# A change to a kernel

A Trainium2 kernel in raw Bass. Each change is traced through the code before it is run; then its result is given, and at the end why.

## The inputs

From the reference program:

~~~python
D_MODEL = 1024
BATCH = 1
SEQ = 512
DEPTH = 1
GRID_W = 64
CTX_LEN = 256
N_HEADS = 8
N_KV_HEADS = 2
HEAD_DIM = 64
GQA_GROUP = N_HEADS // N_KV_HEADS
ATT_WIDTH = N_HEADS * HEAD_DIM
KV_WIDTH = N_KV_HEADS * HEAD_DIM
CONV_WIDTH = D_MODEL - ATT_WIDTH
CONV_GROUPS = 8
CONV_K = 3
WINDOW = 128
BLOCK = 128
ROPE_THETA = 10000.0
N_EXPERTS = 16
EC_CAPACITY_FACTOR = 2
D_EXPERT = 1024
EPS = 1e-6
IN_WIDTH = ATT_WIDTH + 2 * KV_WIDTH + 3 * CONV_WIDTH
SPLIT_POINTS = [ATT_WIDTH, ATT_WIDTH + KV_WIDTH, ATT_WIDTH + 2 * KV_WIDTH,
                ATT_WIDTH + 2 * KV_WIDTH + CONV_WIDTH, ATT_WIDTH + 2 * KV_WIDTH + 2 * CONV_WIDTH]
DEPTH_2 = 2
N_MIXERS = 2
N_POOL_LAYERS = (DEPTH_2 + 1) // 2
N_MLA_LAYERS = DEPTH_2 // 2
POOL_WINDOWS = (2, 4, 8, 16)
N_POOL_GROUPS = len(POOL_WINDOWS)
POOL_GROUP = D_MODEL // N_POOL_GROUPS
N_HEADS_2 = D_MODEL // 128
QK_NOPE = 128
QK_ROPE = 64
QK_HEAD = QK_NOPE + QK_ROPE
V_HEAD = 128
Q_LORA = 3 * D_MODEL // 4
Q_BLOCK = 128
def setup_inputs(seed=0):
    out = dict(first_inputs(seed))
    for name, value in second_inputs(seed + 1).items():
        if name != "x":
            out[name + "_2"] = value
    return out
def setup_inputs(seed=0):
    import zlib
    import numpy as np
    out = dict(_drawn_inputs(seed))
    spreads = {}
    factors = {'ctx': 3.254,
     'b_ada': 4.1,
     'sink': 8.0,
     'g_ffn': 2.806,
     'mla_q_norm_2': 8.0,
     'mla_kv_norm_2': 7.184,
     'mla_q_head_norm_2': 8.0,
     'mla_k_head_norm_2': 8.0}
    for name, (base, spread) in spreads.items():
        noise = np.random.default_rng([zlib.crc32(name.encode()), seed]).standard_normal(out[name].shape)
        drawn = base * np.exp(spread * noise) if base else spread * noise
        out[name] = __import__('jax').numpy.asarray(drawn.astype(out[name].dtype))
    for name, factor in factors.items():
        out[name] = (out[name] * factor).astype(out[name].dtype)
    return out
~~~

## The kernel

This version passes the check below. Parts that the changes do not touch are left out, as marked.

~~~python
from contextlib import ExitStack
import numpy as np
import concourse.bass as bass
from concourse import mybir
F32 = mybir.dt.float32
F32R = mybir.dt.float32r
I32 = mybir.dt.int32
ALU = mybir.AluOpType
ACT = mybir.ActivationFunctionType
AX_X = mybir.AxisListType.X
P = 128
T = 512
C = 256
D = 1024
KD = D // P
H, HD = 8, 64
NB = T // P
# ... lines 18 to 22 left out
MH, NOPE, ROPE = 8, 128, 64
# ... lines 24 to 27 left out
WIDE = HALF_KF * P
# ... lines 29 to 33 left out
COL, NCOLS = {}, 0
for _n, _k in _names:
    COL[_n] = (NCOLS, _k)
    NCOLS += _k
_tables = [("ident", P), ("turn", P), ("lower", H), ("one_row", 15), ("two_rows", 14), ("slot", SLOTS), ("inv_freq", 1), ("rcount", 15)]
TAB, NTAB = {}, 0
# ... lines 40 to 48 left out
    first, rest, before, low = [], [], [], []
# ... lines 50 to 59 left out
def shape_tables():
# ... lines 61 to 85 left out
    window = np.concatenate([zero, zero, ahead, zero, behind, zero, zero, zero, behind], 1).astype(np.float32)
# ... lines 87 to 90 left out
    rope = np.concatenate([np.tile(np.cos(ang).T, (4, 1)), np.tile(np.sin(ang).T, (4, 1))], 1).astype(np.float32)
# ... lines 92 to 96 left out
def build(nc, A, out):
    st = ExitStack()
    with st:
        def sem(name):
            return st.enter_context(nc.semaphore(name))
        base = 16512
        def place(name, shape, dt, at):
            return nc.alloc_sbuf_tensor_at(name, shape, dt, offset=base + at)
        def up(n):
            return (n + 31) // 32 * 32
        KB = 1024
        TILE = T * 4
        X0, HH, HL, G = 0, 16 * KB, 32 * KB, 48 * KB
        ST = G + KF * 2 * TILE
        WH = ST + STAGE * WIDE * 4
        WL = WH + 2 * WIDE * 4
        TM = WL + 2 * WIDE * 4
        CO = TM + 11 * TILE
        x = place("x", [P, KD, T], F32, X0)
        hH = place("hH", [P, KD, T], F32R, HH)
        hL = place("hL", [P, KD, T], F32R, HL)
# ... lines 118 to 121 left out
        rstd = place("rstd", [P, T], F32, TM + TILE)
        ssq = place("ssq", [P, T], F32, TM + 2 * TILE)
        sq = place("sq", [P, 2, T], F32, TM + 3 * TILE)
        hraw = place("hraw", [P, 2, T], F32, TM + 5 * TILE)
        sg = place("sg", [P, 2, T], F32, TM + 7 * TILE)
        gf = place("gf", [P, 2, T], F32, TM + 9 * TILE)
        cols = place("cols", [P, NCOLS], F32, CO)
        tabs = place("tabs", [P, NTAB], F32, CO + up(NCOLS * 4))
        c2 = CO + up(NCOLS * 4) + up(NTAB * 4)
        ones = place("ones", [P, P], F32, c2)
        eps = place("eps", [P, 1], F32, c2 + 512)
        mod = place("mod", [P, 64], F32, c2 + 544)
        gain1 = place("gain1", [P, 3 * KD], F32, c2 + 544 + 256)
        stat = place("stat", [P, 64], F32, c2 + 544 + 256 + 96)
        qstat = place("qstat", [P, 64], F32, c2 + 1152)
        assert base + c2 + 1152 + 256 <= 229368, base + c2 + 1408
        ctx = place("ctx", [P, KD, C], F32, G)
        cH = place("cH", [P, KD, C], F32R, G + 8 * KB)
        cL = place("cL", [P, KD, C], F32R, G + 16 * KB)
        PT = place("PT", [P, 2, 5, T], F32, G)
        adaw = place("adaw", [P, 4, 1024], F32, G + 24 * KB)
# ... lines 143 to 148 stand in the diff
        window_first = place("window_first", [P, C + 2 * P], F32, G + 54 * KB)
        vT = place("vT", [P, T + C], F32, G + 67 * KB)
        V = place("V", [P, 6, P], F32, G + 70 * KB)
        conv = place("conv", [P, 4, T], F32, G + 73 * KB)
        rope = place("rope", [P, 2, T], F32, G + 81 * KB)
        window = place("window", [P, C + 3 * P], F32, G + 85 * KB)
        catH, catL = hH, hL
        ring = place("ring", [P, 2 * RING, 1024], F32, G + 24 * KB)
        xt = place("xt", [P, NB, D], F32, G)
# ... lines 158 to 160 left out
        xs = place("xs", [P, D], F32, G + 16 * KB)
# ... lines 162 to 203 left out
        V2 = place("V2", [P, NB, D], F32, HL)
        prob2 = place("prob2", [P, 4, T], F32, TM + 7 * TILE)
        cmask = place("cmask", [P, T], F32, TM + 6 * TILE)
# ... lines 207 to 211 left out
        pb = [pair[i // 2][:, 512 * (i % 2):512 * (i % 2) + 512] for i in range(8)]
        def col(name, k=0):
            return cols[:, COL[name][0] + k:COL[name][0] + k + 1]
        def tab(name, n=None):
# ... lines 216 to 226 stand in the diff
        out_taken = sem("out_taken")
        sq_done, ssq_done, norm_summed = sem("sq_done"), sem("ssq_done"), sem("norm_summed")
        std_done, rstd_done = sem("std_done"), sem("rstd_done")
        x_normed, rstd_both = sem("x_normed"), sem("rstd_both")
        h_raw, h_hi, h_lo = sem("h_raw"), sem("h_hi"), sem("h_lo")
# ... lines 232 to 238 left out
        p_turned, pt_act, pt_fifth, pv_done = sem("p_turned"), sem("pt_act"), sem("pt_fifth"), sem("pv_done")
        kz_cleared, kz_ready, window_loaded = sem("kz_cleared"), sem("kz_ready"), sem("window_loaded")
        att_hi, att_lo = sem("att_hi"), sem("att_lo")
        logits_summed, wr_scaled, shift_summed, shift_copied = sem("logits_summed"), sem("wr_scaled"), sem("shift_summed"), sem("shift_copied")
# ... lines 243 to 261 left out
        W_IN, W_OUT, FFN1A = 0, 18, 26
# ... lines 263 to 283 left out
        T_MQ = T_MIN + 9
        T_MOUT = T_MQ + 12
        T_FFN2B = T_MOUT + KD
        NX, NCTX, NH2, NFIN, N1A, NMA, N2A, N1B, NMB, NKL, NQL, N2B = range(12)
        KT = [KD] * 9 + [KKV, KQ, KD]
        WID = [T, C] + [T] * 10
# ... lines 290 to 292 left out
        IS_SPLIT = [q not in (NH2, N1A) for q in range(12)]
        FOLDED = [q in (NH2, NFIN, N1A, NMA, N2A, N1B, NMB, NQL, N2B) for q in range(12)]
        RAW0 = [sum(k for r, k in enumerate(KT[:q]) if not FOLDED[r]) for q in range(12)]
        HI0 = [sum(k for r, k in enumerate(KT[:q]) if r not in (NH2, N1A)) for q in range(12)]
        LO0 = [sum(k for r, k in enumerate(KT[:q]) if IS_SPLIT[r]) for q in range(12)]
# ... lines 298 to 304 left out
        def bank(tile):
            return 2 * (tile % 2)
# ... lines 307 to 324 left out
        def shifted(n, it, by=4):
            return n if it is None else it * by + n
        S2 = (6, 7, 0, 1)
# ... lines 328 to 334 stand in the diff
        rstd_of[NCTX] = sg[:, 0, :]
        rstd_of[NKL] = rstd_q[:, :]
        rstd_of[NQL] = rstd_q[:, :]
        both_gains, final_squared = stat[:, 56:64], stat[:, 48:56]
        LAST = (PAIRS - 1) * 24
        kv_tiles = {n: [4, 5] + list(range(keys(n)[0] // P, keys(n)[1] // P)) for n in range(NB)}
# ... lines 341 to 343 left out
        def _(sp):
            sp.dma_start(cols[:, :], A["cols"]).then_inc(cols_loaded, 16)
            def ada(a):
                if 4 <= a < 20:
# ... lines 348 to 354 stand in the diff
                if n >= STAGE:
                    sp.wait_ge(strip_lo, shifted(n - STAGE + 1, it))
                sp.dma_start(stage[:, n % STAGE, 0:width[n]], src).then_inc(strip_landed[n % STAGE], 16)
            def ffn_tiles(n0, f, it):
                for j in range(2):
                    g = j if it is None else it * 2 + j
                    strip(n0 + 2 * j, A["gate"][f][g], it)
                    strip(n0 + 2 * j + 1, A["up"][f][g], it)
            def ffn(n0, f, start=0):
                down = A["down"][f]
                with sp.Fori(start, KF // 2) as i:
                    ffn_tiles(n0, f, i)
                d0 = n0 + 2 * KF
                with sp.Fori(0, KD // 2) as i:
# ... lines 369 to 405 stand in the diff
            for d in range(8, RING):
                experts(d, 0)
            with sp.Fori(0, PAIRS - 1) as i:
                for d in range(24):
                    sp.wait_ge(exp_used, i * 24 + (d + 1))
                    experts((d + RING) % 24, i + (d + RING) // 24)
            for d in range(8):
                sp.wait_ge(exp_used, LAST + d + 1)
                experts(d + RING, PAIRS - 1)
            for d in range(4):
                sp.wait_ge(exp_used, LAST + RING + d + 1)
                sp.dma_start(ring[:, 2 * d:2 * d + 2, :], A["experts"][PAIRS - 1, 20 + d].rearrange("p (e f) -> p e f", e=2)).then_inc(exp_landed[d], 16)
# ... lines 418 to 459 left out
        def _(act):
            def hi(n, it=None):
                if n >= N_STRIPS:
                    return
                landed = 16 * (n // STAGE + 1)
                act.wait_ge(strip_landed[n % STAGE], shifted(landed, it, 16))
                if FFN1A <= n < FFN1A + 2:
                    act.wait_ge(exp_used, LAST + 18)
                elif FFN1A + 2 <= n < FFN1A + 4 and it is None:
                    act.wait_ge(strip_used, FFN1A)
                elif n >= 2:
                    act.wait_ge(strip_used, shifted(n - 1, it))
                act.activation(halves(n)[0], stage[:, n % STAGE, 0:width[n]], ACT.Copy).then_inc(strip_hi, 1)
# ... lines 473 to 476 left out
            def root(q, features, at=6):
                act.wait_ge(norm_summed, q + 1)
                act.wait_ge(ones_set, 2)
                if q:
                    act.wait_ge(rstd_done, q)
                act.activation(std[:, 0:WID[q]], pb[at][:, 0:WID[q]], ACT.Sqrt, bias=eps[:, 0:1], scale=1.0 / features)\
                   .then_inc(std_done, 1)
            def norm_hi(q, dst, shift=None):
                for k in range(KT[q]):
                    act.wait_ge(h_raw, RAW0[q] + k + 1)
                    src = hraw[:, (RAW0[q] + k) % 2, 0:WID[q]]
                    if shift is None:
                        ins = act.activation(dst[:, k, :], src, ACT.Copy)
                    else:
                        ins = act.activation(dst[:, k, :], src, ACT.Identity, bias=mod[:, shift + k:shift + k + 1])
                    ins.then_inc(h_hi, 1)
            def prepare(q, k, src, gain, it=None):
# ... lines 494 to 497 left out
                scale = cols[:, a + k:a + k + 1] if it is None else cols[:, bass.ds(it * 2 + (a + k), 1)]
                dst = (nH if q == NQL else hH)[:, g, :]
                act.activation(dst, src[:, g, :], ACT.Copy, scale=scale).then_inc(h_hi, 1)
            def ffn(n0, t0, f, q):
                def inner(tile, it):
# ... lines 503 to 505 left out
                    dst = gH[:, tile, :] if it is None else gH[:, it * 2 + tile, :]
# ... lines 507 to 526 left out
                def added(m, it):
# ... lines 528 to 530 left out
                    else:
                        act.wait_ge(ssq_done, shifted(SS0[q1] + m, it, 2) if m or it is not None else SS0[q1])
                        src = x[:, m, :] if it is None else x[:, it * 2 + m, :]
                        act.activation(sq[:, (SQ0[q1] + m) % 2, :], src, ACT.Square).then_inc(sq_done, 1)
                def down(e, it):
                    hi(d0 + e + 2, it)
                    hi(d0 + e + 3, it)
                    if q1 < 12:
                        added(e // 2, it)
                    hi(d0 + e + 4, it)
                    hi(d0 + e + 5, it)
                    if q1 < 12:
                        added(e // 2 + 1, it)
                with act.Fori(0, KD // 2 - 1) as i:
                    down(0, i)
# ... lines 546 to 570 stand in the diff
                act.activation(catH[:, 4 + k, :], conv[:, k, :], ACT.Copy).then_inc(cat_hi, 1)
            def att_exp(u):
                lo_, hi_ = keys(UNITS[u][0])
                act.wait_ge(bias_ready, u + 1)
                p = prob[:, u % 4, 0:C + hi_ - lo_ + 1]
                act.activation(p, p, ACT.Exp, bias=stat[:, 16 + u % 4:17 + u % 4], scale=SCALE1,
                               accum_out=stat[:, 20 + u % 4:21 + u % 4]).then_inc(exp_done, 1)
            def att_turned(u):
                n, a, j = UNITS[u]
                act.wait_ge(p_turned, u + 1)
                if n and a == j == 0:
                    act.wait_ge(pv_done, n)
                if len(kv_tiles[n]) == 5:
                    act.activation(PT[:, j, 4, a * P:(a + 1) * P], pb[5][:, 0:P], ACT.Copy).then_inc(pt_fifth, 1)
                act.activation(PT[:, j, 0:4, a * P:(a + 1) * P],
                               pb[4 + 2 * (u % 2)][:, :].rearrange("p (k q) -> p k q", k=4), ACT.Copy).then_inc(pt_act, 1)
# ... lines 587 to 800 left out
        def _(pe):
            def three(ps, lhs, rhs, first, last):
                (lh, ll), (rh, rl) = lhs, rhs
                pe.matmul(ps, lh, rh, start=first, stop=False)
                pe.matmul(ps, lh, rl, start=False, stop=False)
                return pe.matmul(ps, ll, rh, start=False, stop=last)
            def weights(n, c, w=P):
                high, low = halves(n)
                return high[:, c:c + w], low[:, c:c + w]
            def norm_sum(q, at=6):
                pe.wait_ge(ssq_done, SS0[q] + KT[q] + 1)
                if q:
                    pe.wait_ge(std_done, q)
                else:
                    pe.wait_ge(ones_set, 2)
                pe.matmul(pb[at][:, 0:WID[q]], ones[:, :], ssq[:, 0:WID[q]], start=True, stop=True).then_inc(norm_summed, 1)
            def whole(n, tile, kt, high, low, lows_of=None, heads_of=None):
                pe.wait_ge(strip_lo, n + 1)
                pe.wait_ge(out_taken, tile - 1)
                for k in range(kt):
                    if lows_of is not None:
                        pe.wait_ge(h_lo, lows_of + k + 1)
                    if heads_of is not None:
                        pe.wait_ge(att_lo, heads_of + k + 1)
                    mm = three(pb[bank(tile)][:, :], weights(n, k * P), (high[:, k, :], low[:, k, :]), k == 0, k == kt - 1)
                mm.then_inc(strip_used, 1)
            def mod_sum(b):
                pe.wait_ge(ada_added, 8 * (b - 1))
                pe.wait_ge(mod_ready, b)
                for m in range(KD):
                    mm = pe.matmul(pb[7][:, 8 * b + m:8 * b + m + 1], acc[:, b % 2, m * P:(m + 1) * P], ones[:, 0:1], start=True, stop=True)
# ... lines 832 to 874 stand in the diff
                        mm = pe.transpose(pb[4 + i // 4][:, (i % 4) * P:(i % 4 + 1) * P], vT[:, i * P:(i + 1) * P], tab("ident"))
                        if i in (3, 5):
                            mm.then_inc(v_turned, 1)
            def att_scores(u):
                n, a, j = UNITS[u]
                lo_, hi_ = keys(n)
                if u < 2:
                    pe.wait_ge(out_taken, 18)
                    pe.wait_ge(rope_done, 5)
                    pe.wait_ge(kz_cleared, 2)
                else:
                    pe.wait_ge(masked, u - 1)
                q = qT[:, a, n * P:(n + 1) * P]
                pe.matmul(pb[2 * j][:, 0:C], q, kZ[:, j, T:T + C], start=True, stop=True)
# ... lines 889 to 892 left out
            def att_turn(u):
# ... lines 894 to 897 left out
                for k in range(tiles):
# ... lines 899 to 901 left out
                    dst = pb[4 + 2 * (u % 2)][:, k * P:(k + 1) * P] if k < 4 else pb[5][:, 0:P]
                    mm = pe.transpose(dst, prob[:, u % 4, k * P:(k + 1) * P], tab("ident"))
                mm.then_inc(p_turned, 1)
            def att_values(n):
# ... lines 906 to 912 stand in the diff
                for k, v in enumerate(kv_tiles[n]):
                    for j in range(2):
                        mm = pe.matmul(pb[7][64 * j:64 * j + 64, :], V[:, v, 64 * j:64 * j + 64], PT[:, j, k, :],
                                       start=(k == 0), stop=(k == tiles - 1))
                mm.then_inc(pv_done, 1)
            def mixed_out(s, features):
                pe.wait_ge(strip_lo, W_OUT + s + 1)
                pe.wait_ge(cat_lo, 4)
                pe.wait_ge(masked, 31 + s)
                for k in features:
                    mm = three(pb[bank(T_OUT + s)][:, :], weights(W_OUT + s, k * P), (catH[:, k, :], catL[:, k, :]), k == 4, k == 3)
# ... lines 924 to 951 left out
            for s in range(2):
                mixed_out(s, range(4)).then_inc(strip_used, 1)
            for s in range(2, KD):
                whole(W_OUT + s, T_OUT + s, KD, catH, catL)
                logit_part(s - 2)
                turn_x(s - 2)
            for k in (KD - 2, KD - 1):
                logit_part(k)
                if k == KD - 1:
                    pe.wait_ge(ssq_done, SS0[NH2] + KD + 1)
                    for i in range(NB):
# ... lines 963 to 968 stand in the diff
            mm.then_inc(aff_turned, 1)
            pe.wait_ge(top_step, 20)
            for i in range(NB):
# ... lines 972 to 1335 left out
        def _(dve):
            def lo(n, it=None):
                if n >= N_STRIPS:
                    return
                dve.wait_ge(strip_hi, shifted(n + 1, it))
                w = width[n]
                high, low = halves(n)
                dve.tensor_tensor(low, stage[:, n % STAGE, 0:w], high, ALU.subtract).then_inc(strip_lo, 1)
            def clear(q):
                if q:
                    dve.wait_ge(norm_summed, q)
                dve.memset(ssq[:, :], 0.0).then_inc(ssq_done, 1)
            def add(q, k, it=None, src=None):
                dve.wait_ge(sq_done, shifted(SQ0[q] + k + 1, it, 2))
                dve.wait_ge(ssq_done, shifted(SS0[q] + k + 1, it, 2))
                w = WID[q]
                dve.tensor_tensor(ssq[:, 0:w], ssq[:, 0:w], sq[:, (SQ0[q] + k) % 2, 0:w] if src is None else src, ALU.add).then_inc(ssq_done, 1)
# ... lines 1353 to 1355 left out
            def norm_low(q, src, gain, high, low, shift=None):
                w = WID[q]
                dve.wait_ge(rstd_done, q + 1)
                for k in range(KT[q] + 1):
                    if k < KT[q]:
                        if q or k >= 2:
                            dve.wait_ge(h_hi, HI0[q] + max(k - 1, 0))
                            dve.wait_ge(h_lo, LO0[q] + (max(k - 1, 0) if low is not None else 0))
                        dve.scalar_tensor_tensor(out=hraw[:, (RAW0[q] + k) % 2, 0:w], in0=src[:, k, :], scalar=gain(k),
                                                 in1=rstd_of[q][:, 0:w], op0=ALU.mult, op1=ALU.mult).then_inc(h_raw, 1)
                    if k and low is not None:
                        dve.wait_ge(h_hi, HI0[q] + k)
                        raw = hraw[:, (RAW0[q] + k - 1) % 2, 0:w]
                        if shift is None:
                            ins = dve.tensor_tensor(low[:, k - 1, :], raw, high[:, k - 1, :], ALU.subtract)
                        else:
                            ins = dve.scalar_tensor_tensor(out=low[:, k - 1, :], in0=raw, scalar=mod[:, shift + k - 1:shift + k],
                                                           in1=high[:, k - 1, :], op0=ALU.add, op1=ALU.subtract)
                        ins.then_inc(h_lo, 1)
            def lowered(q, k, src, gain, it=None):
                g = k if it is None else it * 2 + k
                a = COL[gain][0]
                scale = cols[:, a + k:a + k + 1] if it is None else cols[:, bass.ds(it * 2 + (a + k), 1)]
# ... lines 1379 to 1382 left out
            def ada(a):
                b, k = divmod(a, KD)
                dve.wait_ge(ada_landed[a % 4], 16 * (a // 4 + 1))
                if k == 0 and b >= 4:
                    dve.wait_ge(mod_summed, b - 1)
                w, v = adaw[:, a % 4, :], stat[:, k:k + 1]
                if k == 0:
                    dve.wait_ge(cond_ready, 1)
                    dve.tensor_scalar(acc[:, b % 2, :], w, v, None, ALU.mult).then_inc(ada_added, 1)
                else:
                    dve.wait_ge(ada_added, a - 16)
                    dve.scalar_tensor_tensor(out=acc[:, b % 2, :], in0=w, scalar=v, in1=acc[:, b % 2, :],
                                             op0=ALU.mult, op1=ALU.add).then_inc(ada_added, 1)
            def mod_take(b):
                dve.wait_ge(mod_summed, b + 1)
                bias = cols[:, COL["b_ada"][0] + 8 * b:COL["b_ada"][0] + 8 * b + 8]
                dve.tensor_tensor(mod[:, 8 * b:8 * b + 8], pb[7][:, 8 * b:8 * b + 8], bias, ALU.add).then_inc(mod_ready, 1)
            def mod_gain(dst, scale_col, g, need):
                dve.wait_ge(mod_ready, need)
                dve.scalar_tensor_tensor(out=gain1[:, dst:dst + 8], in0=mod[:, scale_col:scale_col + 8], scalar=1.0,
                                         in1=cols[:, COL[g][0]:COL[g][0] + 8], op0=ALU.add, op1=ALU.mult).then_inc(gain_ready, 1)
            dve.wait_ge(cols_loaded, 16)
# ... lines 1405 to 1418 stand in the diff
                dve.tensor_tensor(mod[:, at:at + 16], pb[7][:, j:32:2], bias, ALU.add).then_inc(mod_ready, 1)
# ... lines 1420 to 1428 stand in the diff
                    dve.wait_ge(rope_done, r0)
# ... lines 1430 to 1466 stand in the diff
                        dve.wait_ge(conv_part, 3 * i + 1)
                        dve.scalar_tensor_tensor(out=y[:, 1:T], in0=u[:, 0:T - 1], scalar=w3[0], in1=y[:, 1:T],
                                                 op0=ALU.mult, op1=ALU.add).then_inc(conv_part, 1)
                        dve.wait_ge(conv_part, 3 * i + 2)
                        dve.scalar_tensor_tensor(out=y[:, 0:T - 1], in0=u[:, 1:T], scalar=w3[2], in1=y[:, 0:T - 1],
                                                 op0=ALU.mult, op1=ALU.add).then_inc(conv_part, 1)
# ... lines 1473 to 1493 stand in the diff
                    scale_probs(u - 1, att_probs(u - 1))
                    return
                n, a, j = UNITS[u]
                w = C + keys(n)[1] - keys(n)[0]
# ... lines 1498 to 1501 left out
                else:
                    dve.wait_ge(window_loaded, 32)
                dve.tensor_copy(prob[:, u % 4, w:w + 1], stat[:, 48 + head:49 + head])
                dve.wait_ge(scored, u + 1)
                dve.tensor_tensor_reduce(prob[:, u % 4, 0:w], pair[j][:, 0:w], (window if n else window_first)[:, 0:w], 1.0, -3e38,
                                         ALU.add, ALU.max, m2).then_inc(masked, 1)
# ... lines 1508 to 1532 left out
            def residual(n0, t0, q, gain, after=None):
                clear(q)
                for s in range(KD):
                    if n0 + s + 2 != FFN1A and n0 + s + 1 != FFN1A:
                        lo(n0 + s + 2)
                    dve.wait_ge(strip_used, n0 + s + 1)
                    ps = pb[bank(t0 + s)][:, :]
                    dve.scalar_tensor_tensor(out=x[:, s, :], in0=ps, scalar=gain(s), in1=x[:, s, :], op0=ALU.mult, op1=ALU.add)\
                       .then_inc(out_taken, 1)
                    if s:
                        add(q, s - 1)
                        if after:
                            lowered(q, s - 1, x, after)
                add(q, KD - 1)
                if after:
                    lowered(q, KD - 1, x, after)
            dve.wait_ge(wr_loaded, 16)
            dve.wait_ge(gain_ready, 5)
# ... lines 1551 to 1556 stand in the diff
                dve.wait_ge(strip_used, W_OUT + s + 1)
                dve.scalar_tensor_tensor(out=x[:, s, :], in0=pb[bank(T_OUT + s)][:, :], scalar=mod[:, 16 + s:17 + s], in1=x[:, s, :],
# ... lines 1559 to 1564 stand in the diff
            dve.wait_ge(std_done, NH2 + 1)
            dve.reciprocal(stat[:, 20:24], stat[:, 16:20]).then_inc(rstd_done, 1)
            dve.wait_ge(rstd_done, NH2 + 1)
            dve.wait_ge(logits_summed, 1)
            dve.wait_ge(shift_copied, 1)
            for i in range(NB):
                dve.scalar_tensor_tensor(out=af[:, i, :], in0=pb[5][:, i * E:(i + 1) * E], scalar=stat[:, 20 + i:21 + i], in1=shift_row[:, :],
                                         op0=ALU.mult, op1=ALU.add).then_inc(logits_done, 1)
# ... lines 1573 to 1588 left out
            dve.wait_ge(top_step, 17)
            dve.tensor_scalar(work[:, 1, :], work[:, 0, :], 0.0, None, ALU.is_lt).then_inc(top_step, 1)
            dve.wait_ge(top_step, 18)
# ... lines 1592 to 1597 stand in the diff
            final_gain = cols[:, COL["g_final"][0]:COL["g_final"][0] + KD]
            dve.tensor_tensor(final_squared, final_gain, final_gain, ALU.mult).then_inc(gain_ready, 1)
            dve.tensor_tensor(both_gains, cols[:, COL["g_final"][0]:COL["g_final"][0] + KD],
                              cols[:, COL["ffn1a"][0]:COL["ffn1a"][0] + KD], ALU.mult).then_inc(gain_ready, 1)
            def picks(it, p, weighted):
                for k in range(NB):
                    for j in range(2):
                        e = slice(2 * p + j, 2 * p + j + 1) if it is None else bass.ds(it * 2 + (2 * p + j), 1)
                        o = (pickg if weighted else pick)[:, k, 64 * j:64 * j + 64]
                        if weighted:
                            ins = dve.tensor_scalar(o, tab("slot"), posT[:, k, e], af[:, k, e], ALU.is_equal, ALU.mult)
                        else:
                            ins = dve.tensor_scalar(o, tab("slot"), posT[:, k, e], stat[:, 20 + k:21 + k], ALU.is_equal, ALU.mult)
                ins.then_inc(pickg_ready if weighted else pick_ready, 1)
# ... lines 1612 to 1614 left out
            def tokens_turned(it, p):
                dve.wait_ge(xs_turned, count(it, p, 2, 2))
                for k in range(4):
                    ins = dve.tensor_scalar(xsT[:, 4 + k, :], pb[3][:, k * P:(k + 1) * P], gain1[:, 20 + k:21 + k], mod[:, 28 + k:29 + k],
# ... lines 1619 to 1957 left out
        for part in (1, 2, 0):
# ... lines 1959 to 1983 left out
    tabs, window, causal, rope, select = shape_tables()
# ... lines 1985 to 1990 left out
        "w_in": strips(a["w_in"][0][:, cols_in]),
        "w_out": strips(a["w_out"][0][rows_out]),
# ... lines 1993 to 2018 left out
~~~

## The check

Each version is built for the chip and then run in the instruction-level simulator with its race detector on. The run must end, and the outputs must be finite and agree with the reference within bounds. A version can fail by a data race, a semaphore race, a deadlock, NaN or inf, wrong values, a read of memory that it has not written, or a refusal by the build. The simulator fills memory that was never written with NaN and refuses most reads of bytes that still belong to an earlier tile.

## Change 1, to the kernel above

~~~diff
--- before.py
+++ after.py
@@ -143,6 +143,9 @@
         prob = place("prob", [P, 4, 648], F32, G + 24 * KB)
         acc = place("acc", [P, 2, 1024], F32, G + 40 * KB)
         mod_row = place("mod_row", [2, 2048], F32, G + 48 * KB)
+        xn_low, xn_high = place("xn_low", [P, 4, T], F32, G + 56 * KB), place("xn_high", [P, 4, T], F32, G + 73 * KB)
+        gate_w = place("gate_w", [P, 2, 1024], F32, G + 16 * KB)
+        gate_acc = place("gate_acc", [P, 1024], F32, TM + 7 * TILE)
         qT = place("qT", [P, 4, T], F32, G + 56 * KB)
         kT = place("kT", [P, T], F32, G + 64 * KB)
         kZ = place("kZ", [P, 2, T + C], F32, G + 48 * KB)
@@ -216,11 +219,14 @@
             a, k = TAB[name]
             return tabs[:, a:a + (n or k)]
         cols_loaded = sem("cols_loaded")
-        small_loaded, x_loaded, ctx_loaded = sem("small_loaded"), sem("x_loaded"), sem("ctx_loaded")
+        tabs_loaded, rope_loaded = sem("tabs_loaded"), sem("rope_loaded")
+        x_loaded, ctx_loaded = [sem(f"x_loaded{k}") for k in range(KD)], sem("ctx_loaded")
+        xn_done = sem("xn_done")
+        gate_landed = [sem("gate_landed0"), sem("gate_landed1")]
         ones_set = sem("ones_set")
         ada_landed = [sem(f"ada_landed{i}") for i in range(4)]
         cond_ready, ada_used, ada_added = sem("cond_ready"), sem("ada_used"), sem("ada_added")
-        mod_rowed = sem("mod_rowed")
+        mod_rowed, mod_rowed_last = sem("mod_rowed"), sem("mod_rowed_last")
         mod_summed, mod_ready, gain_ready = sem("mod_summed"), sem("mod_ready"), sem("gain_ready")
         strip_landed = [sem(f"strip_landed{i}") for i in range(STAGE)]
         strip_hi, strip_lo, strip_used = sem("strip_hi"), sem("strip_lo"), sem("strip_used")
@@ -328,7 +334,18 @@
         LAG1, LAG = 3, 3
         POOL_BANKS = ((1, 3, 4, 5), (0, 2, 6, 7))
         POOL_STRIP = (2, 3, 1, 0)
-        ROT_AT = {1: 0, 3: 1, 4: 2, 5: 3, 6: 4}
+        SEQ = [2, 3, 4, 0, 1] + list(range(5, 18))
+        K_AT, V_AT, Q_AT = 3, 4, {0: 0, 1: 1, 2: 2, 5: 3}
+        ROT_AT = {2: 0, 3: 1, 4: 2, 5: 3, 6: 4}
+        ROT_Q = [0, 1, 2, None, 3]
+        ADA_AT = [0, 0, 1, 1, 2, 1, 1, 0, 2, 3, 1, 2, 3, 1, 2, 3, 1, 0]
+        ADA_TO = [sum(ADA_AT[:s]) for s in range(19)]
+        GATE_AT = [0, 1, 1, 1, 1, 2, 2, 0]
+        SUM_AT = {10: 2, 14: 3, 17: 4}
+        def by_copy(s):
+            return s in Q_AT or s == V_AT or (s >= 6 and s % 3 == 0)
+        def xn(k):
+            return xn_low[:, k, :] if k < 4 else xn_high[:, k - 4, :]
         def b_units(u):
             return min(max(u - 8, 0), 16)
         rstd_of = [rstd[:, :]] * 12
@@ -348,7 +365,7 @@
                     sp.wait_ge(ada_used, a - 3)
                 elif a >= 20:
                     sp.wait_ge(ada_added, a - 19)
-                k, b = (a // 2, a % 2) if a < 16 else (a % 8, a // 8)
+                b, k = divmod(a, KD)
                 sp.dma_start(adaw[:, a % 4, :], A["w_ada"][k * P:k * P + P, b * 1024:b * 1024 + 1024])\
                   .then_inc(ada_landed[a % 4], 16)
             def strip(n, src, it=None):
@@ -369,37 +386,54 @@
                     for j in range(4):
                         strip(d0 + j, down[i * 4 + j], i)
             for a in range(16):
+                if 2 <= a < 10:
+                    sp.dma_start(x[:, a - 2, :], A["x"][:, (a - 2) * T:(a - 1) * T]).then_inc(x_loaded[a - 2], 16)
                 ada(a)
-                if a == 3:
-                    sp.dma_start(x[:, :, :], A["x"].rearrange("p (k t) -> p k t", k=KD)).then_inc(x_loaded, 16)
-                    sp.dma_start(tabs[:, :], A["tabs"][:, 0:NTAB]).then_inc(small_loaded, 16)
-                if a == 7:
-                    strip(W_IN, A["w_in"][0])
-                    strip(W_IN + 1, A["w_in"][1])
                 if a == 9:
-                    sp.dma_start(ctx[:, :, :], A["ctx"].rearrange("p (k t) -> p k t", k=KD)).then_inc(ctx_loaded, 16)
-            sp.dma_start(rope[:, :, :], A["rope"].rearrange("p (k t) -> p k t", k=2)).then_inc(small_loaded, 16)
+                    sp.dma_start(tabs[:, :], A["tabs"][:, 0:NTAB]).then_inc(tabs_loaded, 16)
+            strip(W_IN, A["w_in"][SEQ[0]])
+            strip(W_IN + 1, A["w_in"][SEQ[1]])
+            sp.dma_start(ctx[:, :, :], A["ctx"].rearrange("p (k t) -> p k t", k=KD)).then_inc(ctx_loaded, 16)
+            strip(W_IN + 2, A["w_in"][SEQ[2]])
+            strip(W_IN + 3, A["w_in"][SEQ[3]])
+            for a in range(16, 20):
+                ada(a)
+            sp.dma_start(rope[:, :, :], A["rope"].rearrange("p (k t) -> p k t", k=2)).then_inc(rope_loaded, 16)
             sp.dma_start(wr[:, :, :], A["w_router"].rearrange("p (k e) -> p k e", k=KD)).then_inc(wr_loaded, 16)
-            for n in range(18):
-                if n == 6:
-                    sp.wait_ge(mod_summed, 2)
-                    sp.dma_start(window[:, :], A["window"][:, 0:C + 3 * P]).then_inc(window_loaded, 16)
-                    sp.dma_start(window_first[:, :], A["window"][:, C + 3 * P:2 * C + 5 * P]).then_inc(window_loaded, 16)
-                if n >= 2:
-                    strip(W_IN + n, A["w_in"][n])
-                if n < 16:
-                    ada(16 + 2 * n)
-                    ada(17 + 2 * n)
-            for n in range(8):
-                strip(W_OUT + n, A["w_out"][n])
+            sp.wait_ge(mod_summed, 2)
+            sp.dma_start(window[:, :], A["window"][:, 0:C + 3 * P]).then_inc(window_loaded, 16)
+            sp.dma_start(window_first[:, :], A["window"][:, C + 3 * P:2 * C + 5 * P]).then_inc(window_loaded, 16)
+            def strip_after(s):
+                if s + 6 < 18:
+                    strip(W_IN + s + 6, A["w_in"][SEQ[s + 6]])
+                else:
+                    strip(W_OUT + s - 12, A["w_out"][s - 12])
+            def gate_tile(j):
+                if j >= 2:
+                    sp.wait_ge(ada_added, 24 + j - 1)
+                sp.dma_start(gate_w[:, j % 2, :], A["w_ada"][j * P:j * P + P, 5 * 1024:6 * 1024]).then_inc(gate_landed[j % 2], 16)
+            for s in range(-2, 18):
+                strip_after(s)
+                if s < 0:
+                    continue
+                for t in range(ADA_TO[s], ADA_TO[s + 1]):
+                    if t + 4 < 24:
+                        ada(16 + t + 4)
+            sp.wait_ge(pv_done, NB)
+            gate_tile(0)
+            gate_tile(1)
+            strip_after(18)
+            gate_tile(2)
+            strip_after(19)
             def experts(d, it):
                 w = 2 * (d % RING)
                 sp.dma_start(ring[:, w:w + 2, :], A["experts"][it, d].rearrange("p (e f) -> p e f", e=2)).then_inc(exp_landed[d % RING], 16)
-            sp.wait_ge(pv_done, NB)
             sp.wait_ge(pt_act, 32)
             sp.wait_ge(att_lo, NB)
             sp.wait_ge(cat_lo, 4)
             for d in range(8):
+                if d < 5:
+                    gate_tile(3 + d)
                 experts(d, 0)
             sp.wait_ge(strip_lo, FFN1A)
             sp.wait_ge(strip_used, FFN1A)
@@ -546,25 +580,46 @@
                 down(2 * KD - 4, None)
             act.wait_ge(cols_loaded, 16)
             act.activation(stat[:, 0:16], cols[:, 0:16], ACT.Silu).then_inc(cond_ready, 1)
-            act.wait_ge(x_loaded, 16)
             for k in range(KD):
+                act.wait_ge(x_loaded[k], 16)
                 square(NX, k, x[:, k, :])
+            root(NX, D)
+            act.wait_ge(ada_used, 8)
+            for half in range(2):
+                act.activation(mod_row[:, half * 512:(half + 1) * 512], pb[half][0:2, :], ACT.Copy).then_inc(mod_rowed, 1)
+            hi(0)
+            hi(1)
+            act.wait_ge(ada_used, 16)
+            act.activation(mod_row[:, 1024:1536], pb[2][0:2, :], ACT.Copy).then_inc(mod_rowed, 1)
+            act.wait_ge(mod_ready, 2)
+            act.wait_ge(gain_ready, 4)
+            for k in range(KD):
+                act.wait_ge(xn_done, k + 1)
+                act.activation(hH[:, k, :], xn(k), ACT.Identity, bias=mod[:, k:k + 1], scale=gain1[:, k:k + 1]).then_inc(h_hi, 1)
             act.wait_ge(ctx_loaded, 16)
             for k in range(KD):
                 square(NCTX, k, ctx[:, k, :])
-            root(NX, D)
-            hi(0)
-            hi(1)
-            act.wait_ge(small_loaded, 32)
-            for half in range(4):
-                act.wait_ge(ada_used, 15 + half // 2)
-                act.activation(mod_row[:, half * 512:(half + 1) * 512], pb[half][0:2, :], ACT.Copy).then_inc(mod_rowed, 1)
-            root(NCTX, D)
-            act.wait_ge(mod_ready, 2)
-            norm_hi(NX, hH, shift=0)
-            norm_hi(NCTX, cH, shift=48)
+            def copy_out(s):
+                if not by_copy(s):
+                    return
+                act.wait_ge(strip_used, s + 1)
+                act.wait_ge(out_taken, s)
+                ps = pb[bank(s)][:, :]
+                if s == V_AT:
+                    act.activation(vT[:, 0:T], ps, ACT.Copy)
+                    ins = act.activation(vT[:, T:T + C], pb[bank(s) + 1][:, 0:C], ACT.Copy)
+                elif s in Q_AT:
+                    ins = act.activation(qT[:, Q_AT[s], :], ps, ACT.Copy)
+                else:
+                    ins = act.activation(sg[:, 0, :], ps, ACT.Copy)
+                ins.then_inc(out_taken, 1)
             for s in range(18):
                 hi(s + 2)
+                copy_out(s)
+                if s == 0:
+                    root(NCTX, D)
+                if s == 1:
+                    norm_hi(NCTX, cH, shift=48)
             act.wait_ge(strip_used, 18)
             for k in range(4):
                 act.wait_ge(out_taken, 9 + 3 * k)
@@ -832,43 +887,54 @@
                 mm.then_inc(mod_summed, 1)
             pe.wait_ge(cond_ready, 1)
             for a in range(16):
-                k, b = a // 2, a % 2
+                b, k = divmod(a, KD)
                 pe.wait_ge(ada_landed[a % 4], 16 * (a // 4 + 1))
                 for half in range(2):
                     mm = pe.matmul(pb[2 * b + half][0:2, :], stat[:, k:k + 9:8], adaw[:, a % 4, half * 512:(half + 1) * 512],
                                    start=(k == 0), stop=(k == KD - 1))
                 mm.then_inc(ada_used, 1)
-                if a == 11:
+                if a == 9:
                     norm_sum(NX)
-            norm_sum(NCTX)
+            pe.wait_ge(tabs_loaded, 16)
             for m in range(2 * KD):
-                if m % 4 == 0:
+                if m % 4 == 0 and m < 12:
                     pe.wait_ge(mod_rowed, m // 4 + 1)
+                if m == 12:
+                    pe.wait_ge(mod_rowed_last, 1)
                 mm = pe.transpose(pb[7][:, 2 * m:2 * m + 2], mod_row[:, m * P:(m + 1) * P], tab("ident", 2)[0:2, :])
             mm.then_inc(mod_summed, 2)
-            for s in range(18):
+            def feature(s, k):
+                pe.wait_ge(h_lo, LO0[NX] + k + 1)
+                if k == 0:
+                    pe.wait_ge(strip_lo, s + 1)
+                return three(pb[bank(s)][:, :], weights(s, k * P), (hH[:, k, :], hL[:, k, :]), k == 0, k == KD - 1)
+            for k in range(6):
+                feature(0, k)
+                feature(1, k)
+            for s in range(2):
+                feature(s, 6)
+                feature(s, 7).then_inc(strip_used, 1)
+            norm_sum(NCTX)
+            for s in range(2, 18):
                 pe.wait_ge(strip_lo, s + 1)
-                if s >= 2:
-                    pe.wait_ge(out_taken, s - 1)
+                pe.wait_ge(out_taken, s - 1)
                 for k in range(KD):
-                    if s == 0:
-                        pe.wait_ge(h_lo, LO0[NX] + k + 1)
                     mm = three(pb[bank(s)][:, :], weights(s, k * P), (hH[:, k, :], hL[:, k, :]), k == 0, k == KD - 1)
-                if s < 2:
+                if s in (K_AT, V_AT):
                     for k in range(KD):
-                        if s == 0:
+                        if s == K_AT:
                             pe.wait_ge(h_lo, LO0[NCTX] + k + 1)
                         mm = three(pb[bank(s) + 1][:, 0:C], weights(s, k * P), (cH[:, k, :], cL[:, k, :]), k == 0, k == KD - 1)
                 mm.then_inc(strip_used, 1)
                 if s in ROT_AT:
                     r = ROT_AT[s]
-                    src = kT[:, 0:T] if r == 0 else qT[:, r - 1, :]
+                    src = kT[:, 0:T] if r == K_AT else qT[:, ROT_Q[r], :]
                     pe.wait_ge(out_taken, s)
                     if r >= 2:
                         pe.wait_ge(rope_done, r - 1)
                     pe.matmul(pb[4 + r % 2][:, :], tab("turn"), src, start=True, stop=True).then_inc(turned, 1)
-                if s in (4, 8, 12, 16):
-                    mod_sum(1 + s // 4)
+                if s in SUM_AT:
+                    mod_sum(SUM_AT[s])
                 if s == 9:
                     pe.wait_ge(rope_done, 5)
                     for i in range(6):
@@ -906,7 +972,7 @@
                 pe.wait_ge(pt_act, 8 * n + 8)
                 pe.wait_ge(v_ready, 2)
                 if n == 0:
-                    pe.wait_ge(mod_ready, 6)
+                    pe.wait_ge(mod_ready, 5)
                 else:
                     pe.wait_ge(att_lo, n)
                 tiles = len(kv_tiles[n])
@@ -963,6 +1029,11 @@
                         mm = pe.matmul(pb[7][:, i:i + 1], ssq[:, i * P:(i + 1) * P], ones[:, 0:1], start=True, stop=True)
                     mm.then_inc(norm_summed, 1)
                 turn_x(k)
+            pe.wait_ge(ada_added, 32)
+            pe.wait_ge(shift_copied, 1)
+            for m in range(KD):
+                mm = pe.matmul(pb[3][:, m:m + 1], gate_acc[:, m * P:(m + 1) * P], ones[:, 0:1], start=True, stop=True)
+            mm.then_inc(mod_summed, 1)
             pe.wait_ge(aff_ready, NB)
             for i in range(NB):
                 mm = pe.transpose(pb[5][0:E, i * P:(i + 1) * P], af[:, i, :], tab("ident"))
@@ -1405,14 +1476,18 @@
             sink = cols[:, COL["sink"][0]:COL["sink"][0] + H]
             dve.tensor_scalar(stat[:, 40:48], sink, -1.0, None, ALU.mult).then_inc(gain_ready, 1)
             dve.tensor_scalar(stat[:, 48:56], sink, 1.0 / SCALE1, None, ALU.mult).then_inc(gain_ready, 1)
-            for q in (NX, NCTX):
-                clear(q)
-                for k in range(KD):
-                    add(q, k)
+            clear(NX)
+            for k in range(KD):
+                add(NX, k)
+            clear(NCTX)
             invert(NX)
+            dve.wait_ge(rstd_done, NX + 1)
+            for k in range(KD):
+                dve.tensor_tensor(xn(k), x[:, k, :], rstd[:, :], ALU.mult).then_inc(xn_done, 1)
             lo(0)
             lo(1)
-            dve.wait_ge(small_loaded, 32)
+            dve.wait_ge(ada_used, 16)
+            dve.tensor_copy(mod_row[:, 1536:2048], pb[3][0:2, :]).then_inc(mod_rowed_last, 1)
             dve.wait_ge(mod_summed, 2)
             bias = cols[:, COL["b_ada"][0]:COL["b_ada"][0] + 16]
             for j, at in ((0, 0), (1, 48)):
@@ -1420,9 +1495,24 @@
             mod_gain(0, 8, "g_mix", 2)
             mod_gain(8, 56, "g_mix", 2)
             dve.wait_ge(gain_ready, 4)
-            norm_low(NX, x, lambda k: gain1[:, k:k + 1], hH, hL, shift=0)
+            dve.wait_ge(xn_done, KD)
+            for k in range(KD + 1):
+                if k < KD:
+                    if k >= 2:
+                        dve.wait_ge(h_lo, LO0[NX] + k - 1)
+                    dve.tensor_scalar(hraw[:, (RAW0[NX] + k) % 2, :], xn(k), gain1[:, k:k + 1], mod[:, k:k + 1], ALU.mult, ALU.add)\
+                       .then_inc(h_raw, 1)
+                if k:
+                    dve.wait_ge(h_hi, HI0[NX] + k)
+                    dve.wait_ge(h_raw, RAW0[NX] + k)
+                    dve.tensor_tensor(hL[:, k - 1, :], hraw[:, (RAW0[NX] + k - 1) % 2, :], hH[:, k - 1, :], ALU.subtract).then_inc(h_lo, 1)
+            for k in range(KD):
+                add(NCTX, k)
+            lo(2)
             invert(NCTX)
+            lo(3)
             norm_low(NCTX, ctx, lambda k: gain1[:, 8 + k:9 + k], cH, cL, shift=48)
+            dve.wait_ge(rope_loaded, 16)
             def rope_finish(dst, rot, sine, cosine, tmp, r0):
                 dve.wait_ge(turned, r0 + 1)
                 if r0:
@@ -1430,37 +1520,26 @@
                 dve.tensor_tensor(tmp, rot, sine, ALU.mult).then_inc(rope_part, 1)
                 dve.tensor_tensor(dst, dst, cosine, ALU.mult).then_inc(rope_part, 1)
                 dve.wait_ge(rope_part, 2 * r0 + 2)
-                if r0 == 0:
+                if r0 == K_AT:
                     dve.tensor_tensor(kZ[0:64, 0, 0:T], dst[0:64, :], tmp[0:64, :], ALU.add).then_inc(kz_ready, 1)
                     dve.tensor_tensor(kZ[64:128, 1, 0:T], dst[64:128, :], tmp[64:128, :], ALU.add).then_inc(rope_done, 1)
                 else:
                     dve.tensor_tensor(dst, dst, tmp, ALU.add).then_inc(rope_done, 1)
-            for s in range(18):
-                if s < 16:
-                    ada(16 + 2 * s)
-                    ada(17 + 2 * s)
-                lo(s + 2)
-                dve.wait_ge(strip_used, s + 1)
+            for s in range(2, 18):
+                if not by_copy(s):
+                    dve.wait_ge(strip_used, s + 1)
+                    dve.wait_ge(out_taken, s)
                 ps = pb[bank(s)][:, :]
-                if s < 2:
-                    dst = (kT, vT)[s]
-                    dve.tensor_copy(dst[:, 0:T], ps)
-                    if s == 0:
-                        dve.wait_ge(kz_cleared, 2)
-                        dve.tensor_copy(kZ[0:64, 0, T:T + C], pb[bank(s) + 1][0:64, 0:C])
-                        dve.tensor_copy(kZ[64:128, 1, T:T + C], pb[bank(s) + 1][64:128, 0:C]).then_inc(out_taken, 1)
-                    else:
-                        dve.tensor_copy(vT[:, T:T + C], pb[bank(s) + 1][:, 0:C]).then_inc(out_taken, 1)
-                elif s < 6:
-                    dve.tensor_copy(qT[:, s - 2, :], ps).then_inc(out_taken, 1)
-                else:
+                if s == K_AT:
+                    dve.tensor_copy(kT[:, 0:T], ps)
+                    dve.wait_ge(kz_cleared, 2)
+                    dve.tensor_copy(kZ[0:64, 0, T:T + C], pb[bank(s) + 1][0:64, 0:C])
+                    dve.tensor_copy(kZ[64:128, 1, T:T + C], pb[bank(s) + 1][64:128, 0:C]).then_inc(out_taken, 1)
+                elif not by_copy(s):
                     i, part = divmod(s - 6, 3)
                     w3 = [cols[:, COL["conv_w"][0] + 3 * i + j:COL["conv_w"][0] + 3 * i + j + 1] for j in range(3)]
                     y, u = gf[:, 0, :], sg[:, 1, :]
-                    if part == 0:
-                        dve.tensor_copy(sg[:, 0, :], ps).then_inc(out_taken, 1)
-                    elif part == 1:
-                        dve.wait_ge(out_taken, s)
+                    if part == 1:
                         dve.tensor_tensor(u, ps, sg[:, 0, :], ALU.mult).then_inc(out_taken, 1)
                         dve.wait_ge(out_taken, s + 1)
                         dve.tensor_scalar(y, u, w3[1], None, ALU.mult).then_inc(conv_part, 1)
@@ -1473,21 +1552,24 @@
                     else:
                         dve.wait_ge(conv_part, 3 * i + 3)
                         dve.tensor_tensor(conv[:, i, :], ps, y, ALU.mult).then_inc(out_taken, 1)
+                lo(s + 2)
                 if s - 1 in ROT_AT:
                     r = ROT_AT[s - 1]
-                    rope_finish(kT[:, 0:T] if r == 0 else qT[:, r - 1, :], pb[4 + r % 2][:, :], rope[:, 1, :], rope[:, 0, :],
+                    rope_finish(kT[:, 0:T] if r == K_AT else qT[:, ROT_Q[r], :], pb[4 + r % 2][:, :], rope[:, 1, :], rope[:, 0, :],
                                 gf[:, 1, :], r)
-                if s in (6, 10, 14):
-                    mod_take(s // 4 + 1)
+                if s in (12, 16):
+                    mod_take(s // 4 - 1)
+                for t in range(ADA_TO[s], ADA_TO[s + 1]):
+                    ada(16 + t)
                 if s == 11:
                     dve.wait_ge(v_turned, 2)
                     dve.tensor_copy(V[:, 0:4, :], pb[4][:, :].rearrange("p (k d) -> p k d", k=4)).then_inc(v_ready, 1)
                     dve.tensor_copy(V[:, 4:6, :], pb[5][:, 0:C].rearrange("p (k d) -> p k d", k=2)).then_inc(v_ready, 1)
-            mod_take(5)
-            mod_gain(16, 32, "g_ffn", 6)
             for k in range(4):
                 dve.wait_ge(cat_hi, k + 1)
                 dve.tensor_tensor(catL[:, 4 + k, :], conv[:, k, :], catH[:, 4 + k, :], ALU.subtract).then_inc(cat_lo, 1)
+            mod_take(4)
+            mod_gain(16, 32, "g_ffn", 5)
             def att_soft(u):
                 if u == len(UNITS):
                     invert_sum(u - 1)
@@ -1551,6 +1633,15 @@
             dve.tensor_tensor(wr_gain[:, :, :], wr[:, :, :], gain1[:, 16:24].unsqueeze(2).broadcast_to([P, KD, E]), ALU.mult).then_inc(wr_scaled, 1)
             dve.tensor_tensor(wr_shift[:, :, :], wr[:, :, :], mod[:, 24:32].unsqueeze(2).broadcast_to([P, KD, E]), ALU.mult).then_inc(wr_scaled, 1)
             clear(NH2)
+            def gate_ada(j):
+                dve.wait_ge(gate_landed[j % 2], 16 * (j // 2 + 1))
+                w, v = gate_w[:, j % 2, :], stat[:, j:j + 1]
+                if j == 0:
+                    dve.tensor_scalar(gate_acc[:, :], w, v, None, ALU.mult).then_inc(ada_added, 1)
+                else:
+                    dve.wait_ge(ada_added, 24 + j)
+                    dve.scalar_tensor_tensor(out=gate_acc[:, :], in0=w, scalar=v, in1=gate_acc[:, :], op0=ALU.mult, op1=ALU.add)\
+                       .then_inc(ada_added, 1)
             for s in range(KD):
                 if W_OUT + s + 2 < FFN1A:
                     lo(W_OUT + s + 2)
@@ -1559,6 +1650,8 @@
                                          op0=ALU.mult, op1=ALU.add).then_inc(out_taken, 1)
                 if s:
                     add(NH2, s - 1)
+                for j in range(sum(GATE_AT[:s]), sum(GATE_AT[:s + 1])):
+                    gate_ada(j)
             dve.wait_ge(shift_summed, 1)
             dve.tensor_copy(shift_row[:, :], pb[3][:, 0:E]).then_inc(shift_copied, 1)
             add(NH2, KD - 1)
@@ -1592,6 +1685,8 @@
             dve.tensor_tensor_scan(scan[:, :], work[:, 1, :], work[:, 1, :], 0.0, ALU.add, ALU.max).then_inc(top_step, 1)
             dve.wait_ge(top_step, 19)
             dve.tensor_tensor(pos[:, :], scan[:, :], work[:, 1, :], ALU.mult).then_inc(top_step, 1)
+            dve.wait_ge(mod_summed, 6)
+            dve.tensor_tensor(mod[:, 40:48], pb[3][:, 0:KD], cols[:, COL["b_ada"][0] + 40:COL["b_ada"][0] + 48], ALU.add).then_inc(mod_ready, 1)
             dve.wait_ge(pos_turned, 1)
             dve.tensor_copy(posT[:, :, :], pb[5][:, 0:NB * E].rearrange("p (i e) -> p i e", i=NB)).then_inc(posT_ready, 1)
             dve.wait_ge(posT_ready, 1)
~~~

### Trace

1. Hunks in order.
- Placement: `xn_low` (G+56..64K), `xn_high` (G+73..81K), `gate_w` (G+16..24K), `gate_acc` (TM+7 TILE).
- Semaphores: split load semaphores, `mod_rowed_last`, `xn_done`, `gate_landed`.
- Schedules: `SEQ`, `K_AT`, `ROT_AT`, `ADA_AT`, `GATE_AT`, `SUM_AT`.
- SP queue: `ada` order, x per row, strips reordered, gate tiles moved late.
- ACT: writes `hH` from `xn`, and `copy_out` drains some banks.
- PE: interleaves strips 0 and 1, moves both norm sums, and adds a gate matmul into `pb[3]`.
- DVE: computes `xn`, fewer drains, `gate_ada`, and a late `mod[:, 40:48]`.

2. Placement. `xn_low` covers exactly `qT`, and `xn_high` exactly `conv`. The first `qT` write is ACT's `copy_out(0)` behind `strip_used` 1. PE gave that after `feature(0, 7)`, which waited `h_lo` 8, so both readers of `xn` are finished. `conv[:, 0]` is written at s=8, later still. `mod_row` ends at G+56K, so it misses `xn_low`.

3. Does PE's mod row path still close? With `b, k = divmod(a, KD)`, banks 0 and 1 close at `ada_used` 8 and banks 2 and 3 at 16. ACT copies halves 0 and 1 after 8 and half 2 after 16; DVE copies half 3 after 16. The transposes wait `mod_rowed` 1, 2, 3 at m=0, 4, 8, and `mod_rowed_last` at m=12. These waits also protect banks 0 and 2 before `feature` writes. One semaphore per engine leaves no ambiguous wait.

4. Start-up cycle? SP issues x rows before `ada(2)` to `ada(9)`; `ada(9)` waits `ada_used` 6. PE at a=9 increments `ada_used`, then `norm_sum(NX)` waits `ssq_done` 9, fed by ACT squares and DVE adds that need only x. `clear(NCTX)` waits `norm_summed` 1. ACT `hi(0)` needs strip 0, issued after `ada(15)`, which needs `ada_used` 12. No cycle.

5. NX normalisation. DVE waits `rstd_done` 1, writes eight `xn`, then waits `mod_summed` 2, `gain_ready` 4 (two sink, two gain) and `xn_done` 8. For k=0 `hraw` slot 0 is written; the k=1 pass then waits `h_hi` 1 and `h_raw` 1 and writes `hL[0]`. At k=2 slot 0 is reused after `h_lo` 1, and the k=8 pass finishes row 7. ACT's fused rounding may differ from DVE's, but `hL` is `hraw - hH`, which carries the difference.

6. NCTX. ACT squares ctx, `hi(2)` waits `strip_used` 1, `copy_out(0)`, then `root(NCTX)`. PE runs `norm_sum(NCTX)` after strip 1. DVE does adds, `lo(2)`, `invert`, `lo(3)`; `hi(3)` needs `strip_used` 2, already given. `norm_low` pairs with ACT's `norm_hi` at s=1. `RAW0[NCTX]` remains 8, matching the retained `h_raw` increments. PE takes the context at s=3 behind `h_lo`.

7. Drains. Takers by s: ACT 0, 1, 2, 4, 5, 6, 9, 12, 15; DVE 3, 7, 8, 10, 11, 13, 14, 16, 17. Is `out_taken` a mixed semaphore? Each taker first waits `out_taken, s`, so the increments form a chain. `sg[:, 0]` is rewritten at s=9 after `out_taken` 9, which covers its reader at s=7. It also held rstd for NCTX; the s=6 write waits `strip_used` 7, behind PE's context waits at s=3.

8. Does `r == K_AT` mix two indices? `SEQ` puts Q0, Q1, Q2, K, V, Q3 at s=0..5. `ROT_AT` turns r=0 at s=2, r=1 at s=3, r=2 at s=4, r=3 at s=5, r=4 at s=6. K must be r=3, its strip position is also 3, and `ROT_Q[3]` is None, so the values agree. r=4 reads `qT[3]`, taken at s=5, behind `out_taken` 6. At s=4 PE needs `rope_done` 1 from DVE s=3; at s=6 it needs 3 from DVE s=5. Both follow earlier strips only.

9. Stream depth. In a dynamic loop four strips advance each landing wait by one 16, so `STAGE` is 4. SP trip s loads strip s+6, waiting `strip_lo` s+3; DVE trip s performs `lo(s+2)`, giving exactly s+3, before its `ada`. `ADA_TO` runs 0,0,0,1,2,4,5,6,6,8,11,12,14,17,18,20,23,24,24. At s=9 DVE uses t=8..10; t=10 is `ada(26)`, issued in SP trip 8 after `ada_added` 7. At s=15 t=22 is `ada(38)`, issued in trip 14 after `ada_added` 19. Both were available.

10. Modulation sums. `mod_sum(2)` at s=10 needs `ada_added` 8, reached at DVE s=8. At s=12 `mod_take(2)` waits `mod_summed` 3, then t=16 reuses acc 0 under the same wait. `mod_sum(3)` at s=14 needs 16 and `mod_ready` 3, both at DVE s=12. `mod_sum(4)` at s=17 needs 24 and `mod_ready` 4, both at s=16. The `mod_ready` 5 that `mod_take(4)` gives matches `mod_gain(16, 32, "g_ffn", 5)` and guards bank 7 for `att_values(0)`. The Trainium skill requires different engines to be kept apart per PSUM bank and quadrant; these waits do that.

11. Gate. `gate_w` overlays `cL` and the end of `PT`; `gate_tile(0)` waits `pv_done` NB. Tile 2 waits `ada_added` 25, produced at DVE s=1, while strip 24 needs `strip_lo` 21, from s=0. At s=6 DVE consumes tiles 6 and 7; tile 7 waits 30, reached at s=5. Each DVE accumulation waits `24 + j`. No cycle.

12. Is `pb[3]` free for the gate matmul? PE waits `ada_added` 32 and `shift_copied` 1, so DVE's `shift_row` read is over. The bias add waits `mod_summed` 6, which is 2+3+1. The later `pb[3]` token transpose depends on picks that DVE makes after this read. Hidden lines decide whether any other value shares `gate_acc`, `gate_w` or `stat[:, 0:8]` at that time; nothing printed writes them.

13. Removed waits. `tabs` reaches PE by `tabs_loaded`; DVE uses come behind `mod_summed` 2 and what follows it. `rope` is guarded by `rope_loaded` before DVE's loop. The block-5 columns are absent from `mod_gain`, and `mod[:, 40:48]` is written before `posT` and the picks.

14. No printed line gives a fault. The riskiest access is the late gate sum in `pb[3]`, closed by `pe.wait_ge(shift_copied, 1)`; next is the hidden reuse of `stat` or of the scratch space. The forecast is a pass.

Verdict before the run: it passes the check (chance of passing: 80 in 100).

### Result

The version passed the check. It also gave the right result on a Trainium2 chip.

## Why change 1 passed

A near version deadlocked:

~~~text
DeadlockException: Deadlock detected!
simulate(): machine quiescent with 11 timeline(s) still parked — deadlock:
  Core 0: SP waits for DVE, DVE waits for ACT, ACT waits for SP.
  The program has branches, so an instruction said to be still to come may never run.
  Core 0: SP is stuck at I-210 (DMACopy, kernel.py:374): strip_lo (Sem133) is 4 and must be >= 5. DVE I-7777 (TensorTensor, kernel.py:1413) would add 1, but DVE is stuck at it; 142 more instructions would add to it.
[cut]
~~~

From that version to this one:

~~~diff
--- before.py
+++ after.py
@@ -413,7 +413,8 @@
                     sp.wait_ge(ada_added, 24 + j - 1)
                 sp.dma_start(gate_w[:, j % 2, :], A["w_ada"][j * P:j * P + P, 5 * 1024:6 * 1024]).then_inc(gate_landed[j % 2], 16)
-            for s in range(18):
-                if s >= 0:
-                    strip_after(s)
+            for s in range(-2, 18):
+                strip_after(s)
+                if s < 0:
+                    continue
                 for t in range(ADA_TO[s], ADA_TO[s + 1]):
                     if t + 4 < 24:
~~~

The delicate place is SP's weight-strip sequence. The prologue issues strips 0 to 3, and `strip_after(s)` issues strip s + 6. Strips 4 and 5 therefore exist only if the loop starts at -2, and `for s in range(-2, 18):` does that. Those two trips wait for `strip_lo` 1 and 2, which `lo(0)` and `lo(1)` supply before DVE enters its loop.

The near version ran `range(18)`, so its first trip issued strip 6. With a depth of 4, strips 6, 7 and 8 wait for `strip_lo` 3, 4 and 5. Four splits are done by then, so SP passes 6 and 7 and parks at 8, as the message says: "strip_lo (Sem133) is 4 and must be >= 5". DVE's fifth split is `lo(4)`, which waits for ACT's `hi(4)`. That needs 32 on `strip_landed[0]`, but only strip 0 has landed there. Strip 4 was never issued, and the next strip for that slot is 8, the one SP holds back. This closes the cycle SP, DVE, ACT.

The rule comes from the code: every strip index that `hi` and `lo` consume must be issued, in order, before a later strip that waits for its consumption. The message names the link from ACT to SP, but its printed part does not show which wait holds ACT; that it is the one in `hi(4)` is read from the code.

The trace in hindsight. Step 9 decided it: "SP trip s loads strip s+6, waiting `strip_lo` s+3" against DVE's `lo(s+2)` is the right balance, and recounts exactly. It did not run trips -2 and -1, which supply strips 4 and 5, so the line the near version lacked was covered only by the general formula. Its depth of 4 was inferred from the loop form; the message's 5 agrees with it, though the message does not name the strip.



Step 12 rested on left-out lines for other uses of `gate_acc`, `gate_w` and `stat[:, 0:8]`. The simulator pass settles that doubt for this check; the separate chip run gave the right result.

To carry over. When a change moves part of a strided prefetch into a prologue and starts the loop at a shifted index, list the issued indices from the first one and check that none is missing between the prologue's last and the loop's first. Then match each slot wait to the consumer trip that supplies it.
